# A change to a kernel

A Trainium2 kernel in raw Bass. Each change is traced through the code before it is run; then its result is given, and at the end why.

## The inputs

From the reference program:

~~~python
D_MODEL = 1024
BATCH = 1
SEQ = 1024
DEPTH = 1
N_MEM = 256
DN_HEADS = 4
DN_HEAD_DIM = 128
DN_CONV = 4
DN_CHUNK = 64
SA_HEADS = 4
SA_HEAD_DIM = 64
SA_KV_RANK = 128
IDX_HEADS = 8
IDX_DIM = 64
IDX_TOPK_MAX = 256
QBLOCK = 128
MEM_HEADS = 4
MEM_HEAD_DIM = 64
DN_WIDTH = DN_HEADS * DN_HEAD_DIM
SA_WIDTH = SA_HEADS * SA_HEAD_DIM
MEM_WIDTH = MEM_HEADS * MEM_HEAD_DIM
MIX_WIDTH = DN_WIDTH + SA_WIDTH + MEM_WIDTH
IN_SPLITS = (
    DN_WIDTH, DN_WIDTH, DN_WIDTH, DN_WIDTH, DN_HEADS, DN_HEADS,
    SA_WIDTH, SA_KV_RANK, SA_WIDTH, IDX_HEADS * IDX_DIM, IDX_DIM, IDX_HEADS,
    MEM_WIDTH, MEM_WIDTH,
)
IN_WIDTH = sum(IN_SPLITS)
DEEPNORM_ALPHA = (2.0 * DEPTH) ** 0.25
DEEPNORM_BETA = (8.0 * DEPTH) ** -0.25
LN_EPS = 1e-5
RMS_EPS = 1e-6
kernel_name = 'hybrid_deltanet_dsa_memory_deepnorm'
_drawn_inputs = setup_inputs
def setup_inputs(seed: int = 0) -> dict:
    key = jax.random.key(seed)
    ks = jax.random.split(key, 14)
    nrm = jax.random.normal
    x = nrm(ks[0], (BATCH, SEQ, D_MODEL), jnp.float32)
    mem = nrm(ks[1], (BATCH, N_MEM, D_MODEL), jnp.float32)
    w_in = nrm(ks[2], (DEPTH, D_MODEL, IN_WIDTH), jnp.float32) * D_MODEL ** -0.5
    v0 = 2 * DN_WIDTH
    w_in = w_in.at[:, :, v0:v0 + DN_WIDTH].multiply(DEEPNORM_BETA)
    conv_w = nrm(ks[3], (DEPTH, DN_CONV, 3 * DN_WIDTH), jnp.float32) * DN_CONV ** -0.5
    dn_a_log = jnp.log(jax.random.uniform(ks[4], (DEPTH, DN_HEADS), jnp.float32, 1.0, 16.0))
    dt = jnp.exp(jax.random.uniform(ks[5], (DEPTH, DN_HEADS), jnp.float32,
                                    float(np.log(1e-3)), float(np.log(1e-1))))
    dn_dt_bias = dt + jnp.log(-jnp.expm1(-dt))
    dn_norm_w = 1.0 + 0.02 * nrm(ks[6], (DEPTH, DN_HEAD_DIM), jnp.float32)
    kv_norm_w = 1.0 + 0.02 * nrm(ks[7], (DEPTH, SA_KV_RANK), jnp.float32)
    w_uk = nrm(ks[8], (DEPTH, SA_HEADS, SA_KV_RANK, SA_HEAD_DIM), jnp.float32) * SA_KV_RANK ** -0.5
    w_uv = nrm(ks[9], (DEPTH, SA_HEADS, SA_KV_RANK, SA_HEAD_DIM), jnp.float32) * (SA_KV_RANK ** -0.5 * DEEPNORM_BETA)
    w_mem_kv = nrm(ks[10], (DEPTH, D_MODEL, 2 * MEM_WIDTH), jnp.float32) * D_MODEL ** -0.5
    w_mem_kv = w_mem_kv.at[:, :, MEM_WIDTH:].multiply(DEEPNORM_BETA)
    w_out = nrm(ks[11], (DEPTH, MIX_WIDTH, D_MODEL), jnp.float32) * (MIX_WIDTH ** -0.5 * DEEPNORM_BETA)
    ln_g = 1.0 + 0.02 * nrm(ks[12], (DEPTH, D_MODEL), jnp.float32)
    ln_b = 0.02 * nrm(ks[13], (DEPTH, D_MODEL), jnp.float32)
    return {'x': x, 'mem': mem, 'w_in': w_in, 'conv_w': conv_w, 'dn_a_log': dn_a_log,
            'dn_dt_bias': dn_dt_bias, 'dn_norm_w': dn_norm_w, 'kv_norm_w': kv_norm_w,
            'w_uk': w_uk, 'w_uv': w_uv, 'w_mem_kv': w_mem_kv, 'w_out': w_out,
            'ln_g': ln_g, 'ln_b': ln_b}
def setup_inputs(seed=0):
    import zlib
    import numpy as np
    out = dict(_drawn_inputs(seed))
    spreads = {}
    factors = {'mem': 6.608,
     'dn_a_log': 2.915,
     'dn_norm_w': 59.472,
     'kv_norm_w': 26.665,
     'w_uk': 2.796,
     'w_mem_kv': 5.886,
     'ln_g': 8.359,
     'ln_b': 7.939}
    for name, (base, spread) in spreads.items():
        noise = np.random.default_rng([zlib.crc32(name.encode()), seed]).standard_normal(out[name].shape)
        drawn = base * np.exp(spread * noise) if base else spread * noise
        out[name] = __import__('jax').numpy.asarray(drawn.astype(out[name].dtype))
    for name, factor in factors.items():
        out[name] = (out[name] * factor).astype(out[name].dtype)
    return out
~~~

## The kernel

This version passes the check below. Parts that the changes do not touch are left out, as marked.

~~~python
from contextlib import ExitStack
import numpy as np
import concourse.bass as bass
from concourse import mybir
P = 128
SEQ, DM = 1024, 1024
NB = SEQ // P
KT = DM // P
NMEM = 256
DNH, DND = 4, 128
SAH, SAD, RANK = 4, 64, 128
IXH, IXD = 8, 64
# ... lines 13 to 25 left out
FLOAT_BITS = 32
COUNT_GROUPS = ((7, 2), (6, 3), (5, 4))
NLEV = 7
BASE = 16
LEV0 = 4
N_MASKS = NLEV - LEV0
DIAG = P // BASE
LANES = NB * DIAG
DIAG_ROW = BASE * P + BASE
# ... lines 35 to 40 stand in the diff
XS_W = SAH * (SEQ + P)
MIXT_AT = 10240
Q_HI_AT, Q_FIRST_AT, QM_FIRST_AT = 6656, 512, 1024
# ... lines 44 to 49 left out
AX = mybir.AxisListType.X
C_ID, C_TRI, C_NEG, C_CAUS, C_ONE, C_LEV, C_KT = 0, 128, 256, 384, 512, 640, 640 + (NLEV - LEV0) * 128
C_BIT = C_KT + SEQ
C_ALL = C_BIT + 32
def shape_constants():
# ... lines 55 to 61 left out
    for i in range(LEV0, NLEV):
        s = 1 << i
        at = C_LEV + (i - LEV0) * P
# ... lines 65 to 71 left out
def score_at(b):
    return sum((i + 1) * P for i in range(2, b))
SCORE_W = score_at(NB)
# ... lines 75 to 85 stand in the diff
    def update():
        while due:
            add(due.pop(0))
    def select(n=1):
        done = 0
        while selection and done < n and not due:
# ... lines 92 to 98 stand in the diff
    add(("split", "ki"))
    for i in range(KT):
        add(("x", 0, i))
# ... lines 102 to 125 left out
    def part_of(h, part, second=(), fourth=()):
        units = [[("proj", h, part, t, s)] for t in range(2) for s in range(4)]
        units[1] = [*second, *units[1]]
        units[3] = [*fourth, *units[3]]
        if part < 2:
            units[3].append(("conv", h, part, 0))
            units[7].append(("conv", h, part, 1))
        return units
    def value_part(h, rest):
        taps = [("tap", h, t, j) for t in range(2) for j in range(4)]
        return [*part_of(h, 2), *[[*u, tap] for u, tap in zip(rest, taps)], [("silu", h, 2)], *rest[len(taps):]]
# ... lines 137 to 147 stand in the diff
    for unit in first_work:
        for u in unit:
# ... lines 150 to 169 stand in the diff
    def scores(b, h):
        return [("sc", b, h, c) for c in range(len(idx_chunks(b)))]
    def pair(kind, h, *rest):
        return [(kind, h, a, *rest) for a in range(2)]
    def keys_in(h):
        return [*pair("tok", h, 1), ("ksum", h)]
    def keys_scaled(h):
# ... lines 177 to 198 stand in the diff
                steps += [1.5, 1.5]
            if s == NLEV - 2 and more:
                steps += keys_in(after)
        steps += [1]
        for b in range(NB):
            if more:
# ... lines 205 to 211 stand in the diff
                steps += [("scanV", h, b), *scores(first_block, n), ("scanS", h, b), *(scores(first_block, 3) if b == NB - 1 else [])]
        if more:
# ... lines 214 to 220 stand in the diff
        units += [[] for _ in range(max(0, 5 - len(units)))]
        for k in range(b + 1):
            if k + 4 < len(units):
                units[k + 4].append(("lat", b, k))
            else:
                units.append([("lat", b, k)])
# ... lines 227 to 238 left out
    last = BLOCK_ORDER[-1]
    for n, b in enumerate(BLOCK_ORDER):
# ... lines 241 to 247 left out
        if nb is not None:
            at = [scores(nb, h) for h in range(SAH)]
# ... lines 250 to 253 left out
        if n == 1:
            before = half_out(prev, 0)
            after = half_out(prev, 1)
# ... lines 257 to 284 left out
        for unit in held[1:]:
            for e in unit:
# ... lines 287 to 293 stand in the diff
def group_of(e):
    k = e[0]
# ... lines 296 to 299 left out
    if k == "side":
# ... lines 301 to 304 left out
def with_splits(plan):
    groups = group_order(plan)
    steps, seen, used, late = [], set(), 0, []
# ... lines 308 to 351 left out
def group_columns():
    side = [OFF["qs"], OFF["qs"] + P, OFF["qm"], OFF["qm"] + P, *[OFF["za"] + i * P for i in range(4)],
# ... lines 354 to 359 left out
    for i, at in enumerate(side):
# ... lines 361 to 364 left out
def build(nc, x, x_t, mem_t, w_groups, conv_t, dn_a_log, dn_dt_bias, dn_norm_w, kv_norm_w, wuk_r, w_uv, wmem_t, wout_t,
          ln_g, ln_b, consts, side_q, side_z, side_mem, side_o, diag_u, diag_x, diag_y, out, plan=None):
    plan = plan or make_plan()
    ctx = ExitStack()
    with ctx:
# ... lines 370 to 373 left out
        def sem(name):
            return ctx.enter_context(nc.semaphore(name))
        cst = sb("cst", C_ALL)
        base = nc.sbuf_base
# ... lines 378 to 395 left out
        kmT = over("kmT", 2 * KT * (DM + P) + 8 * P + SEQ, 2 * NMEM)
        vm = over("vm", 2 * KT * (DM + P) + 8 * P + SEQ + 2 * NMEM, 2 * NMEM)
# ... lines 398 to 400 left out
        qkvT = sb("qkvT", 3 * SEQ)
        q_hi_odd = nc.alloc_sbuf_tensor_at("q_hi_odd_blocks", [P, 4 * P], F32R, offset=nc.sbuf_base)
        stage = sb("stage", 512)
        kst_last = nc.alloc_sbuf_tensor_at("key_stack_last", [P, SEQ], F32R, offset=nc.sbuf_base)
        hbuf = sb("hbuf", 8 + SEQ)
        at_ = nc.sbuf_base
        q2_ = nc.alloc_sbuf_tensor_at("q2", [P, IXH * SEQ], F32R, offset=at_)
# ... lines 408 to 413 stand in the diff
        mix_lo = nc.alloc_sbuf_tensor_at("mix_lo", [P, DM], F32R, offset=nc.sbuf_base + 4 * MIXT_AT)
        arena = sb("arena", 24 * 512)
# ... lines 416 to 426 left out
        junk = sb("junk", 128)
# ... lines 428 to 440 left out
        sm = small[:, :].rearrange("p (b c) -> p b c", b=NB)
        qmTv = qmT[:, :].rearrange("p (i m t) -> p i m t", i=2, m=2)
        def keys_of(h):
            return kst_last[:, :] if h == SAH - 1 else kst_[:, h * SEQ:(h + 1) * SEQ]
        qkv = qkvT[:, :].rearrange("p (a t) -> p a t", a=3)
        q_odd = arena[:, :].rearrange("p (a c) -> p a c", a=2)[:, :, 11 * 512:12 * 512]
# ... lines 447 to 453 stand in the diff
        def key_scale(h):
            return SAD ** -0.5 / SLOPES[h]
        def row(a, i):
            return arena[:, (12 * a + i) * 512:(12 * a + i + 1) * 512]
        def blk(ap, i):
            return ap[:, i * P:(i + 1) * P]
        def part_all(h, part):
            return q_odd if part == 0 and h % 2 else qkv[:, part, :].rearrange("p (a c) -> p a c", a=2)
        def part_block(h, part, b):
# ... lines 463 to 465 left out
        R_KD = (4, 10)
        u_base, step_tmp = row(0, R_X)[0:LANES, 0:BASE * BASE], row(0, R_X)[0:LANES, BASE * BASE:BASE * BASE + BASE * BASE // 4]
# ... lines 468 to 477 left out
        def xs_of(b):
            at = 0 if PLACE[b] % 2 else XS_W - SAH * (b + 1) * P
# ... lines 480 to 502 left out
        css, crs = misc[:, 0:8], misc[:, 8:16]
# ... lines 504 to 513 left out
        ss_k, ln_k, rs_k, f_kb, f_kd = (hsc[:, 16 + 8 * i:24 + 8 * i] for i in range(5))
# ... lines 515 to 518 left out
        bank_of, use_of, count, uses = {}, {}, {k: 0 for k in pools}, [0] * 8
# ... lines 520 to 526 left out
        def ps(key):
            return banks[bank_of[key]]
# ... lines 529 to 534 left out
        def released(key):
            return released_sem[bank_of[key]], use_of[key]
        def fill_of(key):
            return filled_sem[bank_of[key]]
        def release_of(key):
            return released_sem[bank_of[key]]
        small_constants_set = sem("small_constants_set")
        gate_steps_by_dve = sem("gate_steps_by_dve")
        key_hi_ready = sem("key_hi_ready")
        query_hi_ready = sem("query_hi_ready")
        scores_summed = sem("scores_summed")
# ... lines 546 to 554 left out
        k_squares_ready = sem("k_squares_ready")
# ... lines 556 to 559 left out
        keys_scaled = sem("keys_scaled")
# ... lines 561 to 569 left out
        state_outputs_ready = sem("state_outputs_ready")
        k_squares_summed = sem("k_squares_summed")
        inverse_norms_ready = sem("inverse_norms_ready")
# ... lines 573 to 578 stand in the diff
        level_masked = sem("level_masked")
        x_hi_ready = sem("x_hi_ready")
        x_split = sem("x_split")
# ... lines 582 to 588 left out
        order = {}
        seen = {}
# ... lines 591 to 636 left out
        def raw(name):
            at, n = 2048 * (place_of[name] % N_SLOTS), 256 if name in ("mk", "mv") else P
            return ring[:, at:at + KT * n].rearrange("p (k n) -> p k n", k=KT)
        def w_lo(name):
            at = 2048 * (place_of[name] % N_SLOTS)
            return ring_r[:, at:at + 1024].rearrange("p (k n) -> p k n", k=KT)
        def w_hi(name):
            at = 2048 * (place_of[name] % N_SLOTS) + 1024
# ... lines 645 to 793 left out
        def _(pe):
            def group(dst, pairs):
# ... lines 796 to 798 left out
            def project(dst, name, t, chunks):
                for c in chunks:
                    hi, lo = w_hi(name)[:, c, :], w_lo(name)[:, c, :]
# ... lines 802 to 808 left out
            for e in plan:
# ... lines 810 to 838 left out
                elif k == "side":
                    g, t, s = e[1:]
                    key = e[:3]
                    if s == 0:
                        if t == 0:
                            pe.wait_ge(weights_split, order["split", group_of(e)])
# ... lines 845 to 849 left out
                elif k == "idx":
# ... lines 851 to 858 left out
                    lo, hi = idx_chunks(b)[c]
# ... lines 860 to 862 left out
                    group(ps(e)[:, 0:hi - lo], [(qb, khi[:, lo:hi]), (qb, klo[:, lo:hi])]).then_inc(fill_of(e), 1)
                elif k == "gate_sums":
                    if not first(e):
                        pe.wait_ge(*vacated(e))
                    pe.wait_ge(gate_steps_by_dve, 2)
# ... lines 868 to 878 left out
                elif k == "vm":
# ... lines 880 to 882 left out
                    for m in range(2):
                        last = group(ps(e)[:, m * 256:(m + 1) * 256],
# ... lines 885 to 891 stand in the diff
                        last = tp(ps(e)[:, i * P:(i + 1) * P], sm[:, 4 * e[1] + i, 0:P])
                    last.then_inc(fill_of(e), 1)
                elif k == "kh":
# ... lines 895 to 900 left out
                elif k == "proj":
                    h, part, t, s = e[1:]
                    key = ("proj", h, part, t)
                    if s == 0:
                        if t == 0:
                            pe.wait_ge(weights_split, order["split", group_of(e)])
# ... lines 907 to 911 left out
                elif k == "tok":
                    h, a, part = e[1:]
                    if a == 0:
                        pe.wait_ge(silu_done, 3 * h + 1 + (1, 0, 2).index(part))
# ... lines 916 to 920 left out
                elif k == "KBT":
                    h, a = e[1:]
                    pe.wait_ge(*released(("tok", h, a, 1)))
                    if not first(e):
                        pe.wait_ge(*vacated(e))
                    for i in range(4):
                        last = tp(ps(e)[:, i * P:(i + 1) * P], blk(row(a, R_KB), i))
                    last.then_inc(fill_of(e), 1)
# ... lines 929 to 935 stand in the diff
                        col = h * NB + 4 * a + i
                        last = tp(ps(e)[:, i * P:(i + 1) * P], s_G[:, col:col + 1].broadcast_to([P, P]))
                    last.then_inc(fill_of(e), 1)
                elif k in ("U", "At"):
                    h, a = e[1:]
                    pe.wait_ge(*released(("KBT", h, a)))
# ... lines 942 to 947 left out
                elif k == "M":
                    h, a, s = e[1:]
                    pe.wait_ge(level_masked, 2 * N_MASKS * h + 2 * (s - LEV0) + a + 1)
                    if s == LEV0:
                        pe.wait_ge(x_base_loaded, 32 * (h + 1))
                        pe.wait_ge(*released(("At", h, a)))
# ... lines 954 to 960 left out
                elif k == "XY":
                    h, a, s = e[1:]
                    pe.wait_ge(*released(("M", h, a, s)))
# ... lines 964 to 1013 left out
                elif k == "sc":
# ... lines 1015 to 1021 left out
                    lo, hi = idx_chunks(b)[c]
                    if not first(e):
                        pe.wait_ge(*vacated(e))
                    keys = keys_of(h)[:, lo:hi]
# ... lines 1026 to 1109 left out
        def _(dve):
            v = nc.vector
            dve_chain = ctx.enter_context(nc.semaphore("dve_chain"))
            steps = [0]
            def link(ins):
                steps[0] += 1
                ins.then_inc(dve_chain, 1)
                dve.wait_ge(dve_chain, steps[0])
# ... lines 1118 to 1121 left out
            def quad(ap):
                return ap.rearrange("p (b t) -> p b t", b=4)
# ... lines 1124 to 1127 left out
            def conv_tap(h, part, t, j):
                y = part_all(h, part)[:, t, :]
                at = 3 - j
# ... lines 1131 to 1157 left out
            for e in plan:
                k = e[0]
                if k == "x":
                    t, c = e[1:]
                    dve.wait_ge(x_hi_ready, order[e])
                    v.tensor_tensor(x_lo[:, t, c, :], x_raw[:, t, c, :], x_hi[:, t, c, :].bitcast(F32), ALU.subtract).then_inc(x_split, 1)
                elif k == "low" and e[1][:3] != "out":
                    name = e[1]
                    dve.wait_ge(weights_hi_ready, order["split", e[1]])
                    v.tensor_tensor(w_lo(name), raw(name), w_hi(name).bitcast(F32), ALU.subtract).then_inc(weights_split, 1)
                elif k == "smallT":
                    dve.wait_ge(*filled(e))
                    v.tensor_copy(sm[:, :, P:P + 16], ps(e)[:, 0:NB * 16].rearrange("p (b c) -> p b c", b=NB)).then_inc(release_of(e), 1)
                elif k == "cTok":
                    dve.wait_ge(*filled(e))
                    v.tensor_copy(sm[:, 4 * e[1]:4 * e[1] + 4, 0:P], quad(ps(e)[:, :])).then_inc(release_of(e), 1)
                elif k == "wis":
                    dve.wait_ge(*released(("smallT",)))
                    link(v.tensor_scalar(wis, sm[:, :, 136:144], IXH ** -0.5, None, ALU.mult))
                elif k == "kiT":
                    cols = slice(e[1] * 512, (e[1] + 1) * 512)
                    dve.wait_ge(key_hi_ready, order[e])
                    v.tensor_tensor(klo[0:IXD, cols], ps(e)[0:IXD, :], khi[0:IXD, cols].bitcast(F32), ALU.subtract)
                    v.tensor_tensor(klo[IXD:P, cols], ps(e)[0:IXD, :], khi[0:IXD, cols].bitcast(F32), ALU.subtract)
                    v.tensor_copy(ki_raw[IXD:N_KI, cols], ps(e)[IXD:N_KI, :]).then_inc(release_of(e), 1)
                elif k == "qiT":
                    m, t = e[1:]
                    dve.wait_ge(query_hi_ready, order[e])
                    for odd in range(2):
                        hi = q2[0:64, 2 * m + odd, t * 512:(t + 1) * 512].bitcast(F32)
                        last = v.tensor_tensor(q2[64:128, 2 * m + odd, t * 512:(t + 1) * 512], ps(e)[64 * odd:64 * odd + 64, :], hi, ALU.subtract)
                    last.then_inc(release_of(e), 1)
                elif k == "side" and e[1] < 4 and e[3] == 3:
                    key = e[:3]
                    dve.wait_ge(*filled(key))
                    dve.wait_ge(side_stored, 16 * staged_at[e])
                    v.tensor_copy(stage[:, :], ps(key)[:, :]).then_inc(release_of(key), 1)
# ... lines 1195 to 1201 stand in the diff
                    if j == 0:
                        plain = hi - lo - (P if hi == (b + 1) * P else 0)
                        last = v.tensor_scalar(score[:, at + lo:at + lo + plain], r[:, 0:plain], w, None, ALU.mult)
                        if plain < hi - lo:
                            last = v.scalar_tensor_tensor(score[:, at + lo + plain:at + hi], r[:, plain:hi - lo], w,
                                                          cst[:, C_CAUS:C_CAUS + P], ALU.mult, ALU.add)
                    else:
                        dve.wait_ge(scores_summed, order[e] - 1)
                        last = v.scalar_tensor_tensor(score[:, at + lo:at + hi], r[:, 0:hi - lo], w,
                                                      score[:, at + lo:at + hi], ALU.mult, ALU.add)
                    last.then_inc(scores_summed, 1)
                elif k == "update":
                    it = e[1]
                    dve.wait_ge(keys_counted, N_SEL * (it + 1))
# ... lines 1216 to 1246 left out
                elif k == "reach":
# ... lines 1248 to 1250 left out
                    link(v.tensor_scalar(picked_above[:, 0:w], score[:, score_at(b):score_at(b + 1)], t_high[:, one], 0.0, ALU.is_ge, ALU.add,
                                         accum_out=n_low[:, one]))
                elif k == "threshold":
# ... lines 1254 to 1256 left out
                    link(v.tensor_tensor(t_low, t_low, bit_kept, ALU.mult))
                    link(v.tensor_tensor(candidate, t_high, t_low, ALU.add))
# ... lines 1259 to 1278 stand in the diff
                    v.tensor_copy(s_Gt, ps(e)[:, 32:64]).then_inc(release_of(e), 1)
                    dve.wait_ge(*released(e))
                    v.tensor_scalar(s_nG, s_G, -1.0, None, ALU.mult)
                    v.tensor_tensor(s_dG, s_Gt, s_G, ALU.subtract).then_inc(gate_steps_by_dve, 1)
                elif k == "cT" and e[1] == 1:
                    dve.wait_ge(*filled(e))
                    v.tensor_copy(c_half[1], ps(e)[:, :]).then_inc(release_of(e), 1)
                elif k == "kh":
                    m, t = e[1:]
                    dve.wait_ge(head_keys_hi_ready, order[e])
                    for odd in range(2):
                        h = 2 * m + odd
                        keys = keys_of(h)[:, t * 512:(t + 1) * 512]
                        last = v.scalar_tensor_tensor(keys[64:128, :], ps(e)[64 * odd:64 * odd + 64, :], key_scale(h), keys[0:64, :].bitcast(F32),
                                                      ALU.mult, ALU.subtract)
                    last.then_inc(release_of(e), 1)
                elif k == "conv":
# ... lines 1296 to 1301 left out
                    if t == 0 and part == 1 and h:
                        dve.wait_ge(*filled(("At", h - 1, 1)))
                    for j in range(4):
                        conv_tap(h, part, t, j)
                elif k == "tap":
                    h, t, j = e[1:]
                    if j == 0:
                        dve.wait_ge(*released(("proj", h, 2, t)))
                        if t == 0 and h:
                            dve.wait_ge(*filled(("tok", h - 1, 1, 2)))
# ... lines 1312 to 1326 stand in the diff
                        link(v.tensor_tensor(f_kd, rs_k, s_eD[:, hh], ALU.mult))
                    key = ("tok", h, a, 1)
                    qs_ = slice(4 * a, 4 * a + 4)
                    v.tensor_tensor(quad(row(a, R_KB)), quad(ps(key)[:, :]), bc(f_kb[:, qs_], P), ALU.mult).then_inc(keys_scaled, 1)
                    v.tensor_tensor(quad(row(a, R_KD[h % 2])), quad(ps(key)[:, :]), bc(f_kd[:, qs_], P), ALU.mult).then_inc(release_of(key), 1)
                elif k == "At":
                    h, a = e[1:]
                    scaled_by_decay(e, h, a, R_ATT)
                elif k == "tok" and e[3] == 2:
                    h, a, part = e[1:]
                    if a == 0:
                        for c in range(2):
                            dve.wait_ge(*released(("tok", h, c, 0)))
                            v.tensor_reduce(s_ssq[:, h * NB + 4 * c:h * NB + 4 * c + 4], quad(row(c, R_QSQ)), AX, ALU.add).then_inc(q_squares_summed, 1)
                    dve.wait_ge(q_squares_summed, 2 * h + a + 1)
                    dve.wait_ge(*filled(e))
                    cols = slice(h * NB + 4 * a, h * NB + 4 * a + 4)
                    v.tensor_tensor(quad(row(a, R_VB)), quad(ps(e)[:, :]), bc(s_beta[:, cols], P), ALU.mult).then_inc(release_of(e), 1)
                elif k == "GB":
                    h, a = e[1:]
                    dve.wait_ge(*filled(e))
                    v.tensor_tensor(quad(row(a, R_DEC)), quad(ps(e)[:, :]), rep(cst[:, C_NEG:C_NEG + P], 4), ALU.add).then_inc(release_of(e), 1)
                elif k == "U":
                    h, a = e[1:]
                    scaled_by_decay(e, h, a, R_U)
                elif k == "XY":
# ... lines 1353 to 1360 left out
                    v.tensor_tensor(yh, yh, ps(e)[:, 256:512].rearrange(halves, t=w), ALU.subtract).then_inc(release_of(e), 1)
                elif k == "scanV":
# ... lines 1363 to 1365 left out
                    v.tensor_copy(vnew[:, (b % 2) * P:(b % 2 + 1) * P], ps(key)[:, 0:P]).then_inc(release_of(key), 1)
                elif k == "scanS":
                    h, b = e[1:]
                    if b < NB - 1:
# ... lines 1370 to 1377 left out
                        last.then_inc(release_of(key), 1)
# ... lines 1379 to 1409 left out
                elif k == "sc":
                    b, h, c = e[1:]
                    lo, hi = idx_chunks(b)[c]
# ... lines 1413 to 1461 left out
                elif k == "y" and e[3] == 3:
# ... lines 1463 to 1470 left out
                    v.scalar_tensor_tensor(yh, xres[:, i * 512:(i + 1) * 512], ALPHA, ps(e)[:, :], ALU.mult, ALU.add).then_inc(release_of(e), 1)
# ... lines 1472 to 1485 left out
        def _(act):
            sc = nc.scalar
            act_chain = ctx.enter_context(nc.semaphore("act_chain"))
            steps = [0]
            def link(ins):
                steps[0] += 1
                ins.then_inc(act_chain, 1)
                act.wait_ge(act_chain, steps[0])
            def copy(dst, src, scale=1.0):
                return sc.activation(dst, src, ACT.Copy, scale=scale)
            def square_output(h, b):
# ... lines 1497 to 1499 left out
                sc.activation(junk[:, :], o_head[:, b, :], ACT.Square,
                              accum_out=s_oss[:, b * 4 + h:b * 4 + h + 1]).then_inc(output_squares_ready, 1)
            silu_loaded = [False]
            def exp_ln_table():
                if silu_loaded[0]:
                    sc.preload_act_table_set("natural_log_exp_and_others")
                    silu_loaded[0] = False
            sc.preload_act_table_set("natural_log_exp_and_others")
            act.wait_ge(small_constants_set, 1)
            for e in plan:
# ... lines 1510 to 1516 stand in the diff
                    act.wait_ge(x_sem[t * KT // 2 + c // 2], 16)
                    copy(x_hi[:, t, c, :], x_raw[:, t, c, :]).then_inc(x_hi_ready, 1)
# ... lines 1519 to 1531 left out
                elif k == "ckvT":
                    act.wait_ge(*filled(e))
                    copy(ckv_raw[:, e[1] * 512:(e[1] + 1) * 512], ps(e)[:, :]).then_inc(release_of(e), 1)
# ... lines 1535 to 1540 left out
                elif k == "side" and e[1] >= 4 and e[3] == 3:
# ... lines 1542 to 1544 left out
                    sc.activation(stage[:, :], ps(key)[:, :], ACT.Silu).then_inc(release_of(key), 1)
                elif k in STAGED_MEM:
                    act.wait_ge(*filled(e))
                    if staged_at[e]:
                        act.wait_ge(side_stored, 16 * staged_at[e])
                    copy(stage[:, :], ps(e)[:, :]).then_inc(release_of(e), 1)
                elif k == "idx":
# ... lines 1552 to 1560 stand in the diff
                    if it == 0:
                        act.wait_ge(scores_summed, order["idx", b, IXH - 1, len(idx_chunks(b)) - 1])
                    else:
                        act.wait_ge(candidates_ready, it)
                    if order[e] > 2:
# ... lines 1566 to 1575 stand in the diff
                    link(sc.activation(s_neg, s_neg, ACT.Exp))
                    sc.activation(s_neg, s_neg, ACT.Ln, bias=one1)
                    link(sc.activation(crs, css, ACT.Ln, bias=eps_rms, scale=1.0 / RANK))
                    sc.activation(crs, crs, ACT.Exp, scale=-0.5).then_inc(gate_steps_by_act, 1)
                elif k == "gate_sums":
                    act.wait_ge(gate_steps_by_dve, 4)
                    sc.activation(s_eG, s_G, ACT.Exp)
                    sc.activation(s_eD, s_dG, ACT.Exp)
                    sc.activation(s_gl, s_Gt, ACT.Exp).then_inc(gate_steps_by_act, 1)
                elif k == "cT" and e[1] == 0:
                    act.wait_ge(*filled(e))
                    copy(c_half[0], ps(e)[:, :]).then_inc(release_of(e), 1)
                elif k == "kh":
                    m, t = e[1:]
                    act.wait_ge(*filled(e))
                    if m == 1:
                        act.wait_ge(conv_done, 6 * DNH)
# ... lines 1593 to 1596 left out
                elif k == "proj" and e[4] == 3:
# ... lines 1598 to 1603 left out
                    copy(hbuf[:, 3 + t * 512:3 + (t + 1) * 512], ps(key)[:, :]).then_inc(release_of(key), 1)
                elif k == "silu":
                    h, part = e[1:]
                    n = h * 3 + (1, 0, 2).index(part)
                    act.wait_ge(conv_done, 2 * n + 2)
                    sc.activation(part_all(h, part), part_all(h, part), ACT.Silu).then_inc(silu_done, 1)
                elif k == "tok" and e[3] == 1:
                    h, a = e[1:3]
                    if h == 0:
                        act.wait_ge(diag_zeroed, 64)
                    act.wait_ge(*filled(e))
                    sc.activation(row(a, R_KD[h % 2]), ps(e)[:, :], ACT.Square).then_inc(k_squares_ready, 1)
                elif k == "tok" and e[3] == 0:
                    h, a = e[1:3]
                    act.wait_ge(*filled(e))
                    sc.activation(row(a, R_QSQ), ps(e)[:, :], ACT.Square).then_inc(release_of(e), 1)
                elif k == "knorm":
                    h = e[1]
                    act.wait_ge(k_squares_summed, 2 * h + 2)
                    link(sc.activation(ln_k, ss_k, ACT.Ln, bias=eps_rms))
                    sc.activation(rs_k, ln_k, ACT.Exp, scale=-0.5).then_inc(inverse_norms_ready, 1)
# ... lines 1625 to 1632 left out
                elif k == "KBT":
                    h, a = e[1:]
                    act.wait_ge(*filled(e))
                    copy(row(a, R_KBT), ps(e)[:, :]).then_inc(release_of(e), 1)
                elif k == "M":
                    h, a, s = e[1:]
                    act.wait_ge(*filled(e))
                    copy(row(a, R_M1), ps(e)[:, :]).then_inc(release_of(e), 1)
                elif k == "nw":
                    h, a = e[1:]
                    act.wait_ge(*filled(e))
                    copy(row(a, R_NW), ps(e)[:, :], -1.0).then_inc(release_of(e), 1)
# ... lines 1645 to 1653 left out
                elif k == "finals":
                    square_output(DNH - 1, NB - 1)
                    act.wait_ge(q_squares_summed, 2 * DNH)
                    link(sc.activation(s_f.rearrange("p (b h) -> p b h", h=DNH), s_ssq.rearrange("p (h b) -> p b h", h=DNH), ACT.Ln, bias=eps_rms))
                    sc.activation(s_f, s_f, ACT.Exp, scale=-0.5).then_inc(query_norms_ready, 1)
# ... lines 1659 to 1697 left out
        def _(pool):
            g = nc.gpsimd
            pool_chain = ctx.enter_context(nc.semaphore("pool_chain"))
            steps = [0]
            def link(ins):
                steps[0] += 1
                ins.then_inc(pool_chain, 1)
                pool.wait_ge(pool_chain, steps[0])
            def rep(ap, n):
                return ap.unsqueeze(1).broadcast_to([P, n, ap.shape[1]])
            def quad(ap):
                return ap.rearrange("p (b t) -> p b t", b=4)
# ... lines 1710 to 1805 left out
def kernel(**inputs):
# ... lines 1807 to 1814 left out
    for name, pieces in group_columns().items():
        at = 0
# ... lines 1817 to 1833 left out
    for name, a in laid.items():
        a = _np.ascontiguousarray(a)
        arrays[f"in_{name}"] = a
        args.append(nc.dram_tensor(f"in_{name}", a.shape, _mybir.dt.from_np(a.dtype), kind="ExternalInput").ap())
    for name, shape in (("side_q", (4, P, SEQ)), ("side_z", (KT, P, SEQ)), ("side_mem", (2, P, 2 * NMEM)), ("side_o", (NB, P, DNW)),
                        *((f"diag_{n}", (LANES * DIAG_ROW,)) for n in "uxy")):
        args.append(nc.dram_tensor(name, shape, _mybir.dt.float32, kind="Internal").ap())
    args.append(nc.dram_tensor("out_y", (1, SEQ, DM), _mybir.dt.float32, kind="ExternalOutput").ap())
# ... lines 1842 to 1844 left out
~~~

## The check

Each version is built for the chip and then run in the instruction-level simulator with its race detector on. The run must end, and the outputs must be finite and agree with the reference within bounds. A version can fail by a data race, a semaphore race, a deadlock, NaN or inf, wrong values, a read of memory that it has not written, or a refusal by the build. The simulator fills memory that was never written with NaN and refuses most reads of bytes that still belong to an earlier tile. The race detector takes semaphore waits and drains, with what follows from them, as order. Queue order serves between TensorE's matmuls and transposes, except in the row-tile case below; on another engine it does not order a compute instruction's write after an earlier compute instruction's read, whatever the distance. It also counts as data races, when nothing orders them, two engines on one PSUM bank and 32-partition quadrant, reads included; two matmuls from different row tiles of one tiling mode into one bank and quadrant; and two Pool instructions in which different Q7 cores both read or both write the same 16 partitions, the cores being counted from each operand's start partition. A wait on an engine's compute instruction covers its earlier compute instructions. Most reads of SBUF or PSUM bytes last written under another tensor's name are refused, padding included.

## Change 1, to the kernel above

~~~diff
--- before.py
+++ after.py
@@ -35,6 +35,7 @@
 N_SIDE = 12
 STAGED_MEM = ("kmT", "vm")
 N_SLOTS = 3
+N_RELUS = 6
 BLOCK_ORDER = (3, 4, 2, 5, 1, 6, 0, 7)
 SELECT_ORDER = (3, 4, 2, 5, 6, 7)
 PLACE = {b: n for n, b in enumerate(BLOCK_ORDER)}
@@ -75,11 +76,13 @@
 N_SIDE_AHEAD = 16
 N_LAST_FILLED = 5
 LOW_BEHIND = 4
-SELECT_RATE = 0.82
+SELECT_RATE = 0.88
+QUIET = ("fill", 1.5, 0)
 def make_plan():
     plan = []
     add = plan.append
-    selection = [[("count", it, b) for b in group] for it in range(FLOAT_BITS) for group in COUNT_GROUPS]
+    selection = [[("count", 0, NB - 1)]]
+    selection += [[("count", it, b) for b in group] for it in range(1, FLOAT_BITS) for group in COUNT_GROUPS]
     selection += [[("reach", 7), ("reach", 2)], [("reach", 6), ("reach", 3)], [("reach", 5), ("reach", 4), ("threshold",)]]
     selection += [[("dm", b, i), ("dm", b, i + 1)] for b in SELECT_ORDER for i in (0, 2, 4)]
     due = []
@@ -92,7 +95,7 @@
             group = selection.pop(0)
             for e in group:
                 add(e)
-            if group[-1][0] == "count" and group[-1][2] == COUNT_GROUPS[-1][-1]:
+            if group[-1][0] == "count" and group[-1][2] == (COUNT_GROUPS[-1][-1] if group[-1][1] else NB - 1):
                 due.append(("update", group[-1][1]))
             done += 1
         return done
@@ -137,11 +140,20 @@
     def head(h, rest):
         return [*part_of(h, 1), *part_of(h, 0, [("silu", h, 1)]), [("silu", h, 0)], *value_part(h, rest)]
     side = [[("side", g, t, s)] for g in range(N_SIDE) for t in range(2) for s in range(4)]
-    first_work = [*part_of(0, 1), [("kmT",)], [("gates",)], *part_of(0, 0, [("silu", 0, 1)]), [("vm",)], [("gate_sums",)]]
+    add(("gate_inputs",))
+    keys, queries = part_of(0, 1), part_of(0, 0, [("silu", 0, 1)])
+    for i in range(4):
+        keys[2 * i + 1].append(("latent_squares", i))
+    queries[0].append(("gate_values",))
+    queries[3] += [("tok", 0, a, 1) for a in range(2)]
+    queries[6].append(("ksum", 0))
+    first_work = [*keys, [("kmT",)], [("gates",)], *queries, [("vm",)], [("silu", 0, 0)], [("gate_sums",)], [("knorm", 0)]]
     n_units = len(first_work)
     index_tiles = [("idx", b, j, c) for b in range(2, NB) for c in range(len(idx_chunks(b))) for j in range(IXH)]
     for i, e in enumerate(index_tiles):
         add(e)
+        if e[1] > 2 and e[2:] == (4, 0):
+            add(("count", 0, e[1] - 1))
         if (n_units - len(first_work)) * len(index_tiles) < n_units * (i + 1):
             for u in first_work.pop(0):
                 add(u)
@@ -150,20 +162,21 @@
             add(u)
     owed, silus = [0.0], [0]
     first_block = BLOCK_ORDER[0]
-    def woven(steps, todo):
-        whole, at, n_units = sum(s for s in steps if not isinstance(s, tuple)), 0, len(todo)
+    def woven(steps, todo, rate=SELECT_RATE):
+        steps = [s if isinstance(s, tuple) else ("fill", s, rate) for s in steps]
+        whole, at, n_units = sum(s[1] for s in steps if s[0] == "fill"), 0, len(todo)
         for s in steps:
-            if isinstance(s, tuple):
+            if s[0] != "fill":
                 add(s)
                 continue
-            at += s
-            owed[0] += SELECT_RATE
+            at += s[1]
+            owed[0] += s[2]
             update()
             while todo and n_units - len(todo) < n_units * at / whole:
                 for e in todo.pop(0):
                     add(e)
                     silus[0] += e[0] == "silu"
-            if silus[0] == 0:
+            if silus[0] == 0 and s[2]:
                 owed[0] -= select(int(owed[0] >= 1))
             silus[0] = 0
         assert not todo
@@ -177,22 +190,24 @@
         return [*pair("GB", h), ("KB", h, 0)], [("KB", h, 1)]
     def product(h):
         return [*pair("U", h), ("diag_out", h)]
-    ahead = [*keys_in(0), 1, ("knorm", 0), 1, *sum(keys_scaled(0), []), 1, 1, *pair("KBT", 0), 1, 1, *product(0), *[1] * 6, ("base", 0), *[1] * 6, ("diag_back", 0), 2]
-    woven(ahead, [[("silu", 0, 0)], *value_part(0, side[:N_SIDE_AHEAD])])
+    ahead = [*pair("GB", 0), 1, ("KB", 0, 0), ("KB", 0, 1), 1, 1, *pair("KBT", 0), 1, 1, *product(0), *[1] * 5, ("latent_scale",), ("base", 0), *[1] * 6, ("diag_back", 0), 2]
+    woven(ahead, value_part(0, side[:N_SIDE_AHEAD]))
     side = side[N_SIDE_AHEAD:]
     for h in range(DNH):
         more = h + 1 < DNH
         after = h + 1
         steps = [*pair("At", h), *pair("tok", h, 0), ("diag_load", h), 1, 1, *pair("tok", h, 2), 1, 1]
         for s in range(LEV0, NLEV):
-            steps += [*pair("M", h, s), 1.5, 1.5]
+            steps += [*pair("M", h, s), 1.5, QUIET if s == NLEV - 1 and more else 1.5]
             if not more and s < NLEV - 1:
                 steps += [("cT", s - LEV0)]
+            if not more and s > LEV0:
+                steps += [("kh", 0, s - LEV0 - 1)]
             if s == NLEV - 1 and more:
                 steps += [("knorm", after)]
             steps += pair("XY", h, s)
             if s == NLEV - 1 and more:
-                steps += [*keys_scaled(after)[0], 1.5, *keys_scaled(after)[1], *pair("nw", h), 1.5]
+                steps += [*keys_scaled(after)[0], QUIET, *keys_scaled(after)[1], *pair("nw", h), QUIET]
             elif s == NLEV - 1:
                 steps += [1.5, *pair("nw", h), 1.5]
             else:
@@ -205,7 +220,7 @@
                 steps += {1: pair("KBT", after), 2: product(after), 4: [("base", after)], 6: [("diag_back", after)]}.get(b, [])
             if more or b < N_LAST_FILLED:
                 if not more:
-                    steps += [[("q_first",)], [("kh", 0, 0)], [("kh", 0, 1)], [("kh", 1, 0)], [("kh", 1, 1), ("qsplit", first_block), ("qsplit", BLOCK_ORDER[1])]][b]
+                    steps += [[("q_first",)], [], [("kh", 1, 0)], [("kh", 1, 1)], [("qsplit", first_block), ("qsplit", BLOCK_ORDER[1])]][b]
                 steps += [("scanV", h, b), 1.2, ("scanS", h, b), 1]
             else:
                 n = b - N_LAST_FILLED
@@ -214,7 +229,7 @@
             work, side = head(after, side[:16]), side[16:]
         else:
             work, side = side, []
-        woven(steps, work)
+        woven(steps, work, SELECT_RATE if more else 1.0)
     def attention(b):
         units = [[("mpT", b, 0)], [("mpT", b, 1)], *[[("pT", b, k)] for k in range(b + 1)]]
         units[min(3, b + 2)].append(("rinv", b))
@@ -287,7 +302,9 @@
                 add(e)
     for e in [*sum(half_out(last, 1), []), ("rstd", last), ("ln", last)]:
         add(e)
-    assert plan.index(("At", DNH - 1, 1)) < plan.index(("reach", 7))
+    assert plan.index(("scanS", DNH - 2, NB - 1)) < plan.index(("reach", 7))
+    assert plan.index(("At", DNH - 1, 1)) < plan.index(("dm", SELECT_ORDER[0], 1))
+    assert plan.index(("tok", DNH - 1, 1, 2)) < plan.index(("dm", SELECT_ORDER[0], 2))
     assert all(plan.index(("At", h - 1, 1)) < plan.index(("conv", h, 1, 0)) for h in range(1, DNH))
     assert all(plan.index(("silu", h, 1)) < plan.index(("tok", h, 0, 1)) for h in range(DNH))
     return with_splits(plan)
@@ -408,6 +425,7 @@
         khi_ = nc.alloc_sbuf_tensor_at("khi", [P, SEQ], F32R, offset=at_ + 4 * IXH * SEQ)
         klo_ = nc.alloc_sbuf_tensor_at("klo", [P, SEQ], F32R, offset=at_ + 4 * (IXH + 1) * SEQ)
         o_head_ = sb("o_head", SEQ)
+        relus_ = nc.alloc_sbuf_tensor_at("relus", [P, 3 * SEQ], F32, offset=nc.sbuf_base)
         kst_ = sb_r("key_stack", 3 * SEQ)
         q_hi_even = nc.alloc_sbuf_tensor_at("q_hi_even_blocks", [P, 4 * P], F32R, offset=nc.sbuf_base + 4 * Q_HI_AT)
         q_first_lo = nc.alloc_sbuf_tensor_at("q_first_lo", [P, 4 * P], F32R, offset=nc.sbuf_base + 4 * Q_FIRST_AT)
@@ -447,7 +465,8 @@
         wis = wis_[:, :].rearrange("p (b j) -> p b j", b=NB)
         kvw, nrmw = rows[:, 0:128], rows[:, 128:129]
         alog, dtb = rows[:, 129:133], rows[:, 133:137]
-        rbuf = [arena[:, 6144 + i * 512:6656 + i * 512] for i in range(3)]
+        rbuf = [relus_[:, i * 512:(i + 1) * 512] for i in range(N_RELUS)]
+        squares = arena[:, 8704:9728]
         memT = arena[:, 9728:11776].rearrange("p (k t) -> p k t", k=KT)
         ki_raw = qkvT[:, 0:SEQ]
         ckv_raw = qkvT[:, SEQ:2 * SEQ]
@@ -573,6 +592,8 @@
         decays_ready = sem("decays_ready")
         exps_ready = sem("exps_ready")
         gate_steps_by_act = sem("gate_steps_by_act")
+        latents_scaled = sem("latents_scaled")
+        latents_squared = sem("latents_squared")
         output_norms_ready = sem("output_norms_ready")
         ln_rstd_ready = sem("ln_rstd_ready")
         ln_rstd_refined = sem("ln_rstd_refined")
@@ -885,7 +906,7 @@
                                      [(memT[:, c, m * P:(m + 1) * P], raw("mv")[:, c, :]) for c in range(KT)])
                     last.then_inc(fill_of(e), 1)
                 elif k == "cT":
-                    pe.wait_ge(gate_steps_by_dve, 3)
+                    pe.wait_ge(latents_scaled, 1)
                     if not first(e):
                         pe.wait_ge(*vacated(e))
                     for i in range(4):
@@ -929,7 +950,7 @@
                 elif k == "GB":
                     h, a = e[1:]
                     if (h, a) == (0, 0):
-                        pe.wait_ge(gate_steps_by_dve, 4)
+                        pe.wait_ge(gate_steps_by_dve, 3)
                     if not first(e):
                         pe.wait_ge(*vacated(e))
                     for i in range(4):
@@ -1195,7 +1216,7 @@
                 elif k == "idx":
                     b, j, c = e[1:]
                     lo, hi = idx_chunks(b)[c]
-                    r = rbuf[(order[e] - 1) % 3]
+                    r = rbuf[(order[e] - 1) % N_RELUS]
                     at = score_at(b)
                     w = wis[:, b, j:j + 1]
                     dve.wait_ge(*released(e))
@@ -1259,20 +1280,24 @@
                     link(v.tensor_scalar(n_off, candidate, TINY, None, ALU.is_ge))
                     link(v.scalar_tensor_tensor(n_off, candidate, -TINY, n_off, ALU.is_le, ALU.add))
                     link(v.tensor_tensor(candidate, candidate, n_off, ALU.mult))
-                elif k == "gates":
+                elif k == "gate_inputs":
                     hb = "p (h b) -> p h b"
                     dve.wait_ge(r_sem, 64)
+                    dve.wait_ge(*released(("smallT",)))
                     link(v.tensor_tensor(s_y.rearrange(hb, h=4), sm[:, :, 132:136].rearrange("p b h -> p h b"), bc(dtb, NB), ALU.add))
                     link(v.tensor_scalar(s_neg, s_y, -1.0, None, ALU.mult))
                     v.tensor_tensor(s_neg, s_neg, s_y, ALU.min).then_inc(gate_steps_by_dve, 1)
+                elif k == "gate_values":
+                    hb = "p (h b) -> p h b"
                     dve.wait_ge(gate_steps_by_act, 1)
                     link(v.tensor_scalar(s_beta, s_beta, 1.0, None, ALU.add))
                     v.reciprocal(s_beta, s_beta)
                     link(v.scalar_tensor_tensor(s_y, s_y, 0.0, s_neg, ALU.max, ALU.add))
                     v.scalar_tensor_tensor(s_g.rearrange(hb, h=4), s_y.rearrange(hb, h=4), -1.0, bc(ealog, NB), ALU.mult, ALU.mult).then_inc(gate_steps_by_dve, 1)
+                elif k == "latent_scale":
                     for b in range(NB):
                         last = v.scalar_tensor_tensor(sm[:, b, 0:P], sm[:, b, 0:P], crs[:, b:b + 1], kvw, ALU.mult, ALU.mult)
-                    last.then_inc(gate_steps_by_dve, 1)
+                    last.then_inc(latents_scaled, 1)
                 elif k == "gate_sums":
                     dve.wait_ge(*filled(e))
                     v.tensor_copy(s_G, ps(e)[:, 0:32])
@@ -1312,15 +1337,14 @@
                     conv_tap(h, 2, t, j)
                 elif k == "ksum":
                     h = e[1]
-                    if h == 0:
-                        dve.wait_ge(scores_summed, seen["idx"])
-                        dve.wait_ge(gate_steps_by_act, 2)
                     for a in range(2):
                         dve.wait_ge(k_squares_ready, 2 * h + a + 1)
                         v.tensor_reduce(ss_k[:, 4 * a:4 * a + 4], quad(row(a, R_KD[h % 2])), AX, ALU.add).then_inc(k_squares_summed, 1)
                 elif k == "KB":
                     h, a = e[1:]
                     if a == 0:
+                        if h == 0:
+                            dve.wait_ge(gate_steps_by_act, 2)
                         hh = slice(h * NB, (h + 1) * NB)
                         dve.wait_ge(inverse_norms_ready, h + 1)
                         link(v.tensor_tensor(f_kb, rs_k, s_beta[:, hh], ALU.mult))
@@ -1510,7 +1534,7 @@
                 k = e[0]
                 if k in ("silu", "side"):
                     silu_loaded[0] = silu_loaded[0] or k == "silu" or e[1] >= 4 and e[3] == 3
-                elif k in ("gates", "knorm", "GB", "sc", "finals"):
+                elif k in ("gates", "gate_sums", "knorm", "GB", "sc", "finals"):
                     exp_ln_table()
                 if k == "x":
                     t, c = e[1:]
@@ -1552,9 +1576,9 @@
                     b, j, c = e[1:]
                     lo, hi = idx_chunks(b)[c]
                     act.wait_ge(*filled(e))
-                    if order[e] > 3:
-                        act.wait_ge(scores_summed, order[e] - 3)
-                    sc.activation(rbuf[(order[e] - 1) % 3][:, 0:hi - lo], ps(e)[:, 0:hi - lo], ACT.Relu, scale=IXD ** -0.5).then_inc(release_of(e), 1)
+                    if order[e] > N_RELUS:
+                        act.wait_ge(scores_summed, order[e] - N_RELUS)
+                    sc.activation(rbuf[(order[e] - 1) % N_RELUS][:, 0:hi - lo], ps(e)[:, 0:hi - lo], ACT.Relu, scale=IXD ** -0.5).then_inc(release_of(e), 1)
                 elif k == "count":
                     it, b = e[1:]
                     w = (b + 1) * P
@@ -1566,10 +1590,13 @@
                         act.wait_ge(keys_counted, order[e] - 2)
                     sc.activation(signs[order[e] % 2][:, 0:w], score[:, score_at(b):score_at(b + 1)], ACT.Sign, scale=-1.0,
                                   bias=candidate[:, b - 2:b - 1], accum_out=n_low[:, b - 2:b - 1]).then_inc(keys_counted, 1)
+                elif k == "latent_squares":
+                    act.wait_ge(*released(("cTok", e[1] // 2)))
+                    for b in (2 * e[1], 2 * e[1] + 1):
+                        sc.activation(blk(squares, b), sm[:, b, 0:P], ACT.Square, accum_out=css[:, b:b + 1]).then_inc(latents_squared, 1)
                 elif k == "gates":
                     act.wait_ge(gate_steps_by_dve, 1)
-                    for b in range(NB):
-                        link(sc.activation(junk[:, :], sm[:, b, 0:P], ACT.Square, accum_out=css[:, b:b + 1]))
+                    act.wait_ge(latents_squared, NB)
                     sc.activation(s_beta.rearrange("p (h b) -> p h b", h=4), sm[:, :, 128:132].rearrange("p b h -> p h b"), ACT.Exp, scale=-1.0)
                     act.wait_ge(r_sem, 64)
                     sc.activation(ealog, alog, ACT.Exp)
~~~

### Trace

**Step 1. The diff in order.**
- Constants: `N_RELUS = 6`, a new `SELECT_RATE`, and `QUIET`.
- `selection`: iteration 0 keeps only `("count", 0, 7)`. Blocks 2 to 6 of iteration 0 move among the index tiles.
- `due`: the test becomes block 7 for iteration 0.
- `first_work`: gains `latent_squares`, `gate_values`, `tok` part 1, `ksum`, `silu` and `knorm`. `gate_inputs` goes before the index tiles.
- `woven`: triples and a rate. `ahead` is shortened and gains `latent_scale`. The `kh` steps move. Asserts change.
- `relus_`: a new F32 tensor `[P, 3*SEQ]` at `nc.sbuf_base`, between `o_head_` and `kst_`. `rbuf` becomes six slots of it. `squares` is arena 8704:9728.
- Semaphores: `latents_scaled` and `latents_squared` are new. `GB` waits for 3, `cT` waits for `latents_scaled`.
- DVE: `gates` splits three ways, and the first `ksum` waits leave, one going to `KB`.
- ACT: `idx` uses `N_RELUS`, squares get their own step, and `gate_sums` may load a table.

**Step 2. Iteration 0 counts.** Does `update` 0 still see six counts? The condition `e[1] > 2 and e[2:] == (4, 0)` fires for e[1] = 3, 4, 5, 6, 7 and adds blocks 2 to 6. Selection adds block 7. That is six, which matches the six blocks of `SELECT_ORDER`. Each count waits on `scores_summed` up to that block's last tile, so its scores are ready. The `due` test is true at block 7 for iteration 0 and at block 4 afterwards. The count is sound. Where `signs` lies and who first sets `candidate` is left out.

**Step 3. Gate semaphores.** `gate_steps_by_dve` formerly rose at inputs (1), values (2), latent scaling (3), sums (4). Now it rises at inputs, values and sums. `pe.wait_ge(gate_steps_by_dve, 2)` in `gate_sums` still means the values. `GB` at 3 now means the sums.

ACT's `gate_sums` still prints `act.wait_ge(gate_steps_by_dve, 4)` in the shown text. Is that a deadlock? The printed base shows `s_dG` as the increment after `latent_scale`, so its values were 1, 2, 3 and 4. After the change the total needs a recount.

**Step 4. Recount.** `gate_sums` on DVE shows one printed increment on the `s_dG` line, `.then_inc(gate_steps_by_dve, 1)`. The other increments are `gate_inputs` and `gate_values`. The third one, `last.then_inc(gate_steps_by_dve, 1)`, was replaced by `latents_scaled`. The printed total is therefore 3.

The ACT line `act.wait_ge(gate_steps_by_dve, 4)` sits inside `elif k == "gate_sums":`, and the diff has no hunk on it: the last hunk ends at `sc.activation(ealog, alog, ACT.Exp)`. A wait for 4 has no fourth increment among the printed lines. DVE lines left out could hold others, but in the old code the printed increments made exactly 4, and `cT` waited 3 and `GB` waited 4 in agreement. The author's new `GB` wait of 3 agrees with a total of 3. So ACT stops at `gate_sums` for ever.

**Step 5. What hangs behind it.** ACT's second `gate_steps_by_act` increment never comes. ACT's later plan entries never run, `knorm` of head 0 first of all. Then `KB` on DVE waits on `inverse_norms_ready` without end. The run cannot finish unless it is stopped earlier.

**Step 6. The new relu slots.** Who else owns those bytes? `at_ = nc.sbuf_base`, and `q2_` is `[P, IXH * SEQ]` at `at_`, which is words 0 to 8191. `khi` is words 8192 to 9215 and `klo` 9216 to 10239. The overlay allocations do not move the base, since `q_hi_even`, `q_first_lo` and `mix_lo` all use offsets inside the arena that follows.

`o_head_` takes words 0 to 1023, `kst_` words 1024 to 4095, and the arena starts at 4096. The old `rbuf` at arena 6144 was word 10240, just past `klo`. The new `relus_` is words 1024 to 4095, inside `q2_`. With the head index before the token slice in `q2[0:64, 2 * m + odd, t * 512:...]`, a head-major view makes these heads 1, 2 and 3. The view line is left out, but relus takes 3072 words while unused tokens 0 to 255 make up only 2048 words, so under any view live queries are hit.

**Step 7. First trips.** Tile 1 is `("idx", 2, 0, 0)`, 384 wide. ACT writes slot 0, words 1024 to 1407, which is head 1, tokens 0 to 383. Tile 2 is head 1 of block 2, and its query block is tokens 256 to 383, words 1280 to 1407. The ACT relu waits for `filled(e)` of tile 1 only. PE's tile 2 waits at most on the vacated bank of an earlier use. The printed lines show nothing that orders PE's read of head 1 against ACT's write.

Tile 2's relu takes slot 1, head 1 from token 512. Block 4's head 1 tile reads tokens 512 to 639, now relu values under another tensor's name. The old three slots had no such overlap.

**Step 8. Middle and last trips.** Relu 6 writes slot 5, head 3 tokens 512 to 895, and relu 7 returns to slot 0. The `order[e] - N_RELUS` wait guards DVE's reads of the slot, not PE's reads of `q2`. For the later owner `key_stack`, count 0 of block 7 makes ACT wait for the last score before `kh`, so that side closes.

**Step 9. Remaining places.** `tok` of head 0 writes arena 2048 to 2559 on row 4, which is `q2` word 6144, head 6, tokens 0 to 511. It is unit 13 of 22, so it is emitted after tile 48, the end of block 5. Those tokens serve only blocks 2 and 3 by then, and its own `filled` wait follows PE's earlier reads. Its other half is arena 8192 to 8703, clear of `squares`, which ends at 9728 where `memT` begins. `latents_squared` reaches 8 over four steps of two, as `gates` waits.

**Step 10. Forecast.** Two faults stand. The ACT wait for 4 would hang at `gate_sums`, near the end of the index phase. The overlap of `relus` with `q2` is met at the second index tile, long before. Tile 2's read and tile 1's relu touch the same words with no order in either direction, and the refused read under another name comes with it or at block 4. A data race on SBUF between PE and ACT is the likeliest first report, with deadlock as the next candidate if the build looks for it.

Verdict before the run: it fails with a data race (chance of passing: 3 in 100).

### Result

The version failed with a data race.

~~~text
RaceCondition: Single-core race (core 0)
WRITE(relus_72) without proper synchronization with prior op READ(q2_69) which is PE instruction #313, but this WRITE is only synchronized with PE instructions through #306.
Prior Instruction I-814 :  PE Matmult out=[dt.float32@bank5_set:[[512, 128], [1, 384]]] in=[dt.float32r@khi_70_set:[[1024, 128], [1, 384]], dt.float32r@q2_69_set+1280:[[8192, 128], [1, 128]]] start_tensor_calc=True stop_tensor_calc=False tile_size=(128, 128) tile_position=(0, 0) 
Current Instruction I-6880 : ACT Activation wait:S[filled4]>=1 out=[dt.float32@relus_72_set:[[3072, 128], [1, 384]]] in=[dt.float32@bank4_set:[[512, 128], [1, 384]], 0, 0.125, 0] func=ActivationFunctionType.Relu  update:S[released4]++1
~~~

## Trying a fix

Step 7 found it: `q2_69_set+1280` in the prior PE read #313 is tile 2's head 1 query block, and the 384-wide ACT write to `relus_72` is tile 1's slot 0, ordered only through #306. A repair needs slots outside `q2`; step 4's missing fourth increment also needs mending.

~~~diff
--- before.py
+++ after.py
@@ -36,5 +36,5 @@
 STAGED_MEM = ("kmT", "vm")
 N_SLOTS = 3
-N_RELUS = 6
+N_RELUS = 4
 BLOCK_ORDER = (3, 4, 2, 5, 1, 6, 0, 7)
 SELECT_ORDER = (3, 4, 2, 5, 6, 7)
@@ -426,5 +426,4 @@
         klo_ = nc.alloc_sbuf_tensor_at("klo", [P, SEQ], F32R, offset=at_ + 4 * (IXH + 1) * SEQ)
         o_head_ = sb("o_head", SEQ)
-        relus_ = nc.alloc_sbuf_tensor_at("relus", [P, 3 * SEQ], F32, offset=nc.sbuf_base)
         kst_ = sb_r("key_stack", 3 * SEQ)
         q_hi_even = nc.alloc_sbuf_tensor_at("q_hi_even_blocks", [P, 4 * P], F32R, offset=nc.sbuf_base + 4 * Q_HI_AT)
@@ -466,5 +465,5 @@
         kvw, nrmw = rows[:, 0:128], rows[:, 128:129]
         alog, dtb = rows[:, 129:133], rows[:, 133:137]
-        rbuf = [relus_[:, i * 512:(i + 1) * 512] for i in range(N_RELUS)]
+        rbuf = [arena[:, 6144 + i * 512:6656 + i * 512] for i in range(N_RELUS)]
         squares = arena[:, 8704:9728]
         memT = arena[:, 9728:11776].rearrange("p (k t) -> p k t", k=KT)
@@ -1370,4 +1369,6 @@
                     h, a = e[1:]
                     dve.wait_ge(*filled(e))
+                    if (h, a) == (0, 0):
+                        dve.wait_ge(scores_summed, seen["idx"])
                     v.tensor_tensor(quad(row(a, R_DEC)), quad(ps(e)[:, :]), rep(cst[:, C_NEG:C_NEG + P], 4), ALU.add).then_inc(release_of(e), 1)
                 elif k == "U":
@@ -1577,4 +1578,6 @@
                     lo, hi = idx_chunks(b)[c]
                     act.wait_ge(*filled(e))
+                    if order[e] == N_RELUS:
+                        act.wait_ge(diag_zeroed, 64)
                     if order[e] > N_RELUS:
                         act.wait_ge(scores_summed, order[e] - N_RELUS)
@@ -1606,5 +1609,5 @@
                     sc.activation(crs, crs, ACT.Exp, scale=-0.5).then_inc(gate_steps_by_act, 1)
                 elif k == "gate_sums":
-                    act.wait_ge(gate_steps_by_dve, 4)
+                    act.wait_ge(gate_steps_by_dve, 3)
                     sc.activation(s_eG, s_G, ACT.Exp)
                     sc.activation(s_eD, s_dG, ACT.Exp)
~~~

Four slots fill arena 6144 to 8191, past `klo` and below the key squares at 8192, so no relu meets `q2`. The first `GB` on DVE waits for the last score before rows are reused, and ACT's wait for 3 has its increment. The fourth slot is new ground: a zero source likely lies near it, hence the `diag_zeroed` wait, which could stall if zeroing comes late. Left-out bank assignments may hide another fault, so the odds are about even. Chance of passing: 50 in 100.

The patched version deadlocked.

~~~text
DeadlockException: Deadlock detected!
simulate(): machine quiescent with 23 timeline(s) still parked — deadlock:
  core 0 I-286: parked on SemWait { wait: SyncWait { sync_type: semaphore, id: 108, ant_name: Some("released0"), wait_mode: sem_ge_imm, wait_value: Some(32), wait_reg: None }, receive_overhead_ns: 0 }
  core 0 I-3133: parked on DeviceAcquire { device: Engine { engine: PE, component: WAIT_STAGE }, role: OTHER, parts: DeviceParts { mask: 65535, mode: 0 } }
  core 0 I-3133: parked on SemWait { wait: SyncWait { sync_type: semaphore, id: 108, ant_name: Some("released0"), wait_mode: sem_ge_imm, wait_value: Some(32), wait_reg: None }, receive_overhead_ns: 29 }
  core 0 I-3135: parked on DeviceAcquire { device: Engine { engine: PE, component: WAIT_STAGE }, role: OTHER, parts: DeviceParts { mask: 65535, mode: 0 } }
[cut]
~~~

### A second try, on top of the first

The first fault is gone; a deadlock that it hid now shows. `I-286` and PE's `I-3133` both park on `released0` at 32; the message is cut after that. PE likely waits for a bank that it has not finished filling. A `side` tile spans four units, and the fills of head 3 sum to 34 for 32 units. At 13, where level 5 emits `("cT", 1)` and `("kh", 0, 0)`, 13 units are out, so the fourth tile has one of its four. With two banks in turn, as is likely, `cT` takes the other bank and `kh` wants the open tile's. The moved `kh` step set this off. It must follow that tile's close, at 16, just before level 6's `M`.

~~~diff
--- before.py
+++ after.py
@@ -199,9 +199,11 @@
         steps = [*pair("At", h), *pair("tok", h, 0), ("diag_load", h), 1, 1, *pair("tok", h, 2), 1, 1]
         for s in range(LEV0, NLEV):
+            if not more and s == NLEV - 1:
+                steps += [("kh", 0, 0)]
             steps += [*pair("M", h, s), 1.5, QUIET if s == NLEV - 1 and more else 1.5]
             if not more and s < NLEV - 1:
                 steps += [("cT", s - LEV0)]
-            if not more and s > LEV0:
-                steps += [("kh", 0, s - LEV0 - 1)]
+            if not more and s == NLEV - 1:
+                steps += [("kh", 0, 1)]
             if s == NLEV - 1 and more:
                 steps += [("knorm", after)]
~~~

At 16 the unit count is 16, so the fourth tile is closed before `("kh", 0, 0)` asks for its bank. `("kh", 0, 1)` then falls alone inside the fifth tile, and `("kh", 1, 0)` alone inside the seventh, so neither wants an open tile's bank under two banks in turn. `("kh", 1, 1)` falls between tiles. The bank rule stands in lines left out, and the later `dm` steps and the attention phase have not yet run, so a further race remains possible. Chance of passing: 57 in 100.

The patched version passed the check.

Within the check the passing run bears out both repairs, though the patched version was not run on a chip. It cures the faults, giving up two of six relu slots and moving `("kh", 0, 0)` from 13 to 16, still ahead of its place before the change. The `diag_zeroed` wait and the two-bank rule were guesses at left-out lines; no hunk of the first try was tested alone. "It must follow that tile's close" goes too far: under two banks in turn, moving `("cT", 1)` past the close and leaving `("kh", 0, 0)` at 13 would also separate the two (not run).

## Why change 1 failed

The first rule is the check's: only waits and drains order two engines. The Trainium skill's overview page likewise calls unsynchronised access to one memory a real hazard. Before the change `rbuf` lay past `klo`, so its slots needed no order against PE's query reads. A chip would meet the fault too: beyond the race, tile 2's Relu writes words 1536 to 1919, over queries that block 4 needs later (not run).

The second rule is that an in-order engine must not wait for the release of a bank whose tile it has still to finish: the filling instructions stand behind the wait. The Trainium skill's page on hangs names such unsatisfiable waits as a usual cause. Before the change `("kh", 0, 0)` came at 25.2 of 34, with 24 units out and six tiles closed. Moving it back between tiles ended the deadlock, which fits two banks in turn; the pools themselves are left out.

The trace in hindsight. The forecast of a data race was right, and step 7 decided it. Step 6 left the view of `q2` open; the message's offset 1280 settles it as head-major. Step 1 saw that the `kh` steps move, but no step counted the `side` units around them, so the deadlock went unseen.

Step 9 is false at "It is unit 13 of 22" when units are counted from one: 8 keys, `kmT` and `gates` precede the queries, so `queries[3]` is unit 14; tile 48 is right.

Step 5 is false at "`knorm` of head 0 first of all": with 80 tiles, `gate_sums` is emitted after tile 73 and `knorm` after tile 77, so the Relus of tiles 74 to 77 stand between on ACT. Its sentence on `KB` is false too: DVE would stop sooner, at tile 74's `idx` step, where `dve.wait_ge(*released(e))` waits for a Relu that never runs.

The wait for 4 on `gate_steps_by_dve` is absent from the patched version, which waits for 3; the hang it would cause was not run. The 80 tiles rest on `idx_chunks`, which is left out.

To carry over. When a scratch buffer is moved onto an overlay, add up its word range against every tensor whose range may meet it, from whatever base that tensor is placed, and for each slot's first write look for a wait that covers the other engine's later reads of those words. When an increment is moved to a new semaphore, recount every wait on the old one. When a step is moved among tiles that are filled over several units, count which tile is open there and which bank the step will ask for.
